# A change to a kernel

A Trainium2 kernel in raw Bass. Each change is traced through the code before it is run; then its result is given, and at the end why.

## The inputs

From the reference program:

~~~python
D_MODEL = 1024
BATCH = 1
SEQ = 512
DEPTH = 2
GRID_W = 64
MIX_WIDTH = 2 * D_MODEL
FOURIER_WIDTH = MIX_WIDTH // 2
N_FOURIER_GROUPS = 4
FOURIER_GROUP = FOURIER_WIDTH // N_FOURIER_GROUPS
ATTN_WIDTH = MIX_WIDTH - FOURIER_WIDTH
HEAD_DIM = 128
N_Q_HEADS = ATTN_WIDTH // HEAD_DIM
N_KV_HEADS = 2
Q_PER_KV = N_Q_HEADS // N_KV_HEADS
KV_WIDTH = N_KV_HEADS * HEAD_DIM
Q_BLOCK = 128
ROPE_THETA = 10000.0
ROPE_AXIS_DIM = HEAD_DIM // 2
RNN_WIDTH = MIX_WIDTH
N_RNN_BLOCKS = 16
RNN_BLOCK = RNN_WIDTH // N_RNN_BLOCKS
CONV_WIDTH = 4
CONV_LEFT = 2
RG_LRU_C = 8.0
NORM_EPS = 1e-6
EVEN_IN_WIDTH = 2 * FOURIER_WIDTH + ATTN_WIDTH + 2 * KV_WIDTH + ATTN_WIDTH
EVEN_SPLITS = (FOURIER_WIDTH,
               2 * FOURIER_WIDTH,
               2 * FOURIER_WIDTH + ATTN_WIDTH,
               2 * FOURIER_WIDTH + ATTN_WIDTH + KV_WIDTH,
               2 * FOURIER_WIDTH + ATTN_WIDTH + 2 * KV_WIDTH)
DEPTH_2 = 1
CHUNK = 64
EPS = 1e-6
GDN_HEADS = 8
GDN_DK = 128
def setup_inputs(seed=0):
    out = dict(first_inputs(seed))
    for name, value in second_inputs(seed + 1).items():
        if name != "x":
            out[name + "_2"] = value
    return out
def setup_inputs(seed=0):
    import zlib
    import numpy as np
    out = dict(_drawn_inputs(seed))
    spreads = {}
    factors = {'q_gain': 8.0,
     'k_gain': 4.675,
     'gate_a_b': 8.0,
     'gate_x_b': 5.785,
     'gdn_out_norm_w_2': 3.96,
     'hgrn_out_norm_w_2': 2.722,
     'norm_xattn_w_2': 5.196,
     'norm_mem_w_2': 5.15,
     'router_group_b_2': 64.0,
     'router_expert_b_2': 30.743,
     'final_norm_w_2': 7.628,
     'norm_ffn_w_2': 8.0}
    for name, (base, spread) in spreads.items():
        noise = np.random.default_rng([zlib.crc32(name.encode()), seed]).standard_normal(out[name].shape)
        drawn = base * np.exp(spread * noise) if base else spread * noise
        out[name] = jnp.asarray(drawn.astype(out[name].dtype))
    for name, factor in factors.items():
        out[name] = (out[name] * factor).astype(out[name].dtype)
    return out
~~~

## The kernel

This version passes the check below. Parts that the changes do not touch are left out, as marked.

~~~python
from contextlib import ExitStack
import numpy as np
import concourse.bass as bass
from concourse import mybir
F32 = mybir.dt.float32
F32R = mybir.dt.float32r
I32 = mybir.dt.int32
U32 = mybir.dt.uint32
ACT = mybir.ActivationFunctionType
ALU = mybir.AluOpType
AX = mybir.AxisListType
P = 128
SEQ = 512
NT = SEQ // P
D = 1024
KD = D // P
# ... lines 17 to 19 left out
GROUPS, GROUP = 4, 256
# ... lines 21 to 29 left out
NE = NG * EPG
FF = 512
BLK = 64
NRB = SEQ // BLK
OVER = 2 * SEQ // BLK - 1
BLOCKS = NE + OVER
RAW = 4
SPL = 2
UNIT = 4 * 512
def constants():
# ... lines 40 to 42 left out
    half = GROUP // 2
    out["c_dft_c"] = (np.concatenate([np.cos(ang)[:, :half + 1], np.sin(ang)[:, 1:half]], 1) / np.sqrt(GROUP)).astype(np.float32)
    s = np.arange(SEQ)
    half = SEQ // 2
    quarter = half // 2
    def turn(k, s):
        return 2.0 * np.pi * ((s[:, None] * k[None, :]) % SEQ) / SEQ
    even, odd = np.arange(0, half + 1, 2), np.arange(1, half, 2)
# ... lines 51 to 82 left out
def build(nc, io):
    ctx = ExitStack()
    sems = {}
    REUSED = {
# ... lines 87 to 118 left out
        "l2_var": ("qk_var", 1),
        "s_o": ("z_act", 18),
        "mg_hi": ("fw_hi", KD),
        "l2_sq": ("ix", 2 * RB),
        "l2_std": ("qk_std", 1),
        "g_act": ("lam_exp", 1),
        "g_ecum": ("lb_sig", 1),
        "s_ws": ("z_done", GROUPS),
        "s_ope": ("y_done", KD),
        "s_ds": ("fw_done", KD),
        "l2_ss": ("par_T", 4),
        "g_cum": ("gate_done", 4 * RB),
        "router_in": ("h_saved", 16),
        "last_in": ("h_back", 16),
        "late_in": ("dft_in", 96),
# ... lines 134 to 144 stand in the diff
        "hnT_pe": ("g_kvT", 2 * HEADS),
        "rt_taken": ("g_ready", 1),
        "rt_exp": ("l2_inv", 2),
        "rt_act": ("ab_act", 2),
        "summed": ("g_kv", 2 * HEADS),
        "g_intra": ("rg_a", 2 * RB),
        "g_decT": ("conv2_base", 3 * HEADS),
        "g_DT": ("conv_base", RB),
        "cum_out": ("rg_sqrt", 2 * RB // BATCH),
        "cum_saved": ("x_in1", 16),
        "cum_back": ("x_in2", 16),
        "l2_saved": ("x_in3", 16),
        "l2_back": ("x_in0", 16),
    }
    def after(name, n):
        return sem(name), (REUSED[name][1] + n if name in REUSED else n)
    def sem(name):
        if name in REUSED:
            name = REUSED[name][0]
        if name not in sems:
            sems[name] = ctx.enter_context(nc.semaphore(name))
        return sems[name]
    BASE = 16512
    cursor = [BASE]
    def place(name, shape, dtype=F32):
        n = int(np.prod(shape[1:])) * 4
        t = nc.alloc_sbuf_tensor_at(name, shape, dtype, offset=cursor[0])
# ... lines 172 to 181 left out
    def view(name, region, shape, dtype=F32, at=0):
        return nc.alloc_sbuf_tensor_at(name, shape, dtype, offset=regions + region * REG + at)
# ... lines 184 to 187 left out
    rope_at = cursor[0]
# ... lines 189 to 192 left out
    mark_a = place("mark_a", [P, 2])
# ... lines 194 to 196 left out
    psum = [ctx.enter_context(nc.psum_tensor(f"bank{b}", [P, 512], F32)) for b in range(8)]
    def dram(name, shape):
        return nc.dram_tensor(name, shape, F32, kind="Internal").ap()
    h_dram = dram("h_dram", [SEQ, D])
    hT_dram = nc.dram_tensor("hT_dram", [P, KD, SEQ], F32R, kind="Internal").ap()
    hn_dram = dram("hn_dram", [2 * SEQ + 1, D])
    r_dram = dram("r_dram", [SEQ, D])
    y_dram = dram("y_dram", [2 * SEQ + 1, D])
# ... lines 205 to 214 left out
    evac_total = {"A": 0, "D": 0}
    used_total = [0]
    def panel(srcs, evac, nj=4):
        us = [unit(s) for s in srcs]
        for u in us[:-1]:
            used_total[0] += 1
            u["free"] = ("unit_used", used_total[0])
        p = dict(units=[u["split"] for u in us], evac=evac, nj=nj, done=done_total[0], at=evac_total[evac])
        done_total[0] += nj
        evac_total[evac] += nj
        us[-1]["free"] = ("panel_done", done_total[0])
# ... lines 226 to 229 left out
    def two_panels(firsts, lasts, evac):
        us = [[unit(s) for s in srcs] for srcs in firsts]
        ends = [unit(s) for s in lasts]
        for u in us[0] + us[1]:
# ... lines 234 to 236 left out
        for head, end in zip(us, ends):
# ... lines 238 to 243 left out
    def wcol(w, c0, k0=0, rows=D):
# ... lines 245 to 249 left out
    C2 = [AB + 2 * HEADS + D * k for k in range(7)]
    pn = {}
    pn["f_in"] = [panel(wcol(even_in, c), "A") for c in (0, 512)]
    pn["f_gate"] = [panel(wcol(even_in, D + c), "A") for c in (0, 512)]
    pn["qkv"] = [panel(wcol(even_in, 2 * D + c), "A") for c in (0, 512, 1024)]
    pn["a_gate"] = [panel(wcol(even_in, 2 * D + 1536 + c), "A") for c in (0, 512)]
    pn["even_out"] = [panel(wcol(even_out, c, rows=2 * D), "D") for c in (0, 512)]
    pn["xr"], pn["r_gate"] = [], []
    for c in range(0, RNN, 512):
        pn["xr"] += [tall(odd_in, c, "D"), tall(odd_in, c + 256, "D")]
        pn["r_gate"] += [tall(odd_in, RNN + c, "A"), tall(odd_in, RNN + c + 256, "A")]
    oo = [wcol(odd_out, c, rows=RNN) for c in (0, 512)]
    pn["odd_out"] = two_panels([oo[0][:3], oo[1][:3]], [oo[0][3], oo[1][3]], "D")
    TALL = pn["xr"][0]
    OUT0 = panels[pn["odd_out"][0]]["units"][0]
    pn["qkv2"] = [tall(w2, c, "D") for c in range(0, AB, 256)]
    pn["og_a"] = [panel(wcol(w2, C2[0] + c), "A") for c in (0, 512)]
    pn["gate_a"] = [panel(wcol(w2, C2[5] + c), "A") for c in (0, 512)]
    pn["br_a"] = [panel(wcol(io["w_branch_a_2"][0], c), "D") for c in (0, 512)]
# ... lines 269 to 273 left out
    pn["br_b"] = [panel(wcol(io["w_branch_b_2"][0], c), "D") for c in (0, 512)]
    pn["mix_out"] = [panel(wcol(io["w_out_2"][0], c), "D") for c in (0, 512)]
    pn["xk"] = [panel(wcol(io["xattn_wkv_2"][0], c), "A") for c in (0, 512)]
    pn["xv"] = [panel(wcol(io["xattn_wkv_2"][0], D + c), "A", nj=MEM // P) for c in (0, 512)]
    pn["xq"] = [panel(wcol(io["xattn_wq_2"][0], c), "A") for c in (0, 512)]
    pn["xo"] = [panel(wcol(io["xattn_wo_2"][0], c), "D") for c in (0, 512)]
    resid = view("resid", 0, [P, NT, D])
    hT_hi, hT_lo = view("hT_hi", 1, [P, KD, SEQ], F32R), view("hT_lo", 2, [P, KD, SEQ], F32R)
    xs = view("xs", 3, [P, NT, D])
    prow = view("prow", 7, [P, 3, P], at=12288)
    normed = {"even": xs, "odd": view("xs_odd", 4, [P, NT, D]), "final": view("xs_final", 7, [P, NT, D]), "x": xs, "ffn": xs, "last": xs}
# ... lines 285 to 306 left out
    probs += [nc.alloc_sbuf_tensor_at(f"probs{2 + b}", [P, SEQ], F32, offset=rope_at + 2048 * b) for b in range(2)]
# ... lines 308 to 316 left out
    final_gain = view("final_gain", 3, [P, D])
# ... lines 318 to 334 left out
    og = view("og", 3, [P, NT, D])
# ... lines 336 to 342 left out
    hv = view("hv", 4, [P, NT, D])
# ... lines 344 to 348 left out
    mem_tok, mem_xs = view("mem_tok", 5, [P, MEM // P, D]), view("mem_xs", 5, [P, MEM // P, D], at=8192)
    memT_hi, memT_lo = view("memT_hi", 6, [P, KD, MEM], F32R), view("memT_lo", 6, [P, KD, MEM], F32R, at=8192)
    xqT, xkT = view("xqT", 3, [P, KD, SEQ]), view("xkT", 4, [P, KD, MEM])
    xv = view("xv", 4, [P, MEM // P, D], at=8192)
# ... lines 353 to 355 left out
    scan_mask = nc.alloc_sbuf_tensor_at("scan_mask", [P, SEQ], F32, offset=rope_at)
    out_norm = nc.alloc_sbuf_tensor_at("out_norm", [P, 2, HD], F32, offset=rope_at + 2048)
    gdn_par = nc.alloc_sbuf_tensor_at("gdn_par", [P, 2, HEADS], F32, offset=rope_at + 3072)
    hnT = view("hnT", 4, [P, KD, SEQ])
    ffn_gain = view("ffn_gain", 7, [P, D])
# ... lines 361 to 374 left out
    before = scratch("before", [P, NT + 1, NE])
# ... lines 376 to 386 left out
    tok_of = scratch("tok_of", [BLK, BLOCKS + 1], I32)
    over = scratch("over", [P, OVER + 1], I32)
    hot_r = view("hot_r", 5, [P, 2 * NT, BLK], at=6144)
    hot_b = view("hot_b", 5, [P, 2 * NT, BLOCKS + 1], at=4096)
    eraw = [raw[(len(units) + k) % RAW] for k in range(4)] + [view(f"eraw{k}", 2, [P, 4, 512], at=8192 * k) for k in range(2)]
    e_hi, e_lo = [], []
    for k in range(6):
        if k < 2:
            m = (len(split_of) + k) % SPL
            e_hi.append(w_hi[m])
            e_lo.append(w_lo[m])
        else:
            r = (1, 3, 4, 7)[k - 2]
            e_hi.append(view(f"e_hi{k}", r, [P, 4, 512], F32R))
            e_lo.append(view(f"e_lo{k}", r, [P, 4, 512], F32R, at=8192))
    xg = view("xg", 5, [BLK, D])
    bT = view("bT", 5, [P, KD, 2, BLK], F32R, at=4096)
    g_rows, u_rows = (view(n, 5, [P, FF // P, P], at=at) for n, at in (("g_rows", 8192), ("u_rows", 10240)))
    fold = view("fold", 5, [P, BLK], at=12288)
# ... lines 406 to 413 stand in the diff
    T0, T1, T2, T3 = 200, 232, 264, 296
    ABC, GG, BETA, NBETA, CUM, ECUM, EREST, SB, ELAST, PICK, DEC8 = 328, 392, 424, 456, 488, 520, 552, 584, 616, 648, 712
    qk_gain = small[:, ABC:ABC + 2 * HD].rearrange("p (k d) -> p k d", d=HD)
    def col(c, n=1):
        return small[:, c:c + n]
    def pcol(c, n=1):
        return par[:, c:c + n]
    def f32(ap):
        return ap.bitcast(F32)
    class Chain:
        def __init__(self, eng, name):
            self.eng, self.sem, self.n = eng, sem(name), 0
        def __call__(self, ins):
            self.n += 1
            ins.then_inc(self.sem, 1)
# ... lines 429 to 441 left out
    for k in range(RAW):
        slot = (len(units) + k) % RAW
        REUSED[f"e_in{k}"] = (f"raw_in{slot}", 16 * len(range(slot, len(units), RAW)))
# ... lines 445 to 471 left out
    def _(sp):
        x_rows = io["x"][0].rearrange("(t p) d -> p t d", p=P)
        def x_tiles(ts):
            for t in ts:
                sp.dma_start(resid[:, t], x_rows[:, t]).then_inc(sem(f"x_in{t}"), 16)
        sp.dma_start(ident, io["c_masks"][0]).then_inc(sem("first_in"), 16)
        sp.dma_start(prow[G_EVEN:G_EVEN + KD, 0], io["even_norm"][0].rearrange("(r p) -> r p", p=P)).then_inc(sem("first_in"), 16)
        x_tiles((0, 1))
        for u in units:
# ... lines 481 to 483 left out
            if n >= RAW:
                sp.wait_ge(sem("lo_done"), units[n - RAW]["split"] + 1)
# ... lines 486 to 488 left out
            sp.dma_start(dst, u["src"]).then_inc(sem(f"raw_in{s}"), 16)
# ... lines 490 to 495 left out
        def fetch(b, e, ks, first=False):
            for k in ks:
                if not first:
                    if k < 4:
                        sp.wait_ge(sem("gu_lo"), 4 * b + (k - 3))
                    else:
                        sp.wait_ge(sem("d_lo"), 2 * b + (k - 5))
                sp.dma_start(eraw[k][:], expert(e, k)).then_inc(sem(f"e_in{k}"), 16)
        GU, DN = range(4), (4, 5)
        for k in GU:
            u = units[len(units) - RAW + k]
            sp.wait_ge(sem("lo_done"), u["split"] + 1)
            fetch(0, 0, [k], True)
        together(sp, 20)
        fetch(0, 0, DN, True)
        fetch(1, 1, GU)
        with sp.Fori(1, NE - 1) as e:
            fetch(e + 1, e + 1, GU)
            fetch(e, e, DN)
        fetch(NE - 1, NE - 1, DN)
        together(sp, 23)
        n_over = sp.value_load(over[0:1, OVER:OVER + 1], min_val=0, max_val=OVER)
        with sp.If(n_over > 0):
            with sp.Fori(NE, BLOCKS) as b:
                e = sp.value_load(over[0:1, bass.ds(b - NE, 1)], min_val=0, max_val=NE - 1)
                fetch(b, e, GU)
                fetch(b, e, DN)
            sp.wait_ge(sem("y_saved"), 16 * BLOCKS)
# ... lines 524 to 530 stand in the diff
            sp.wait_ge(sem("norm_rows"), at_row("last", t))
            sp.dma_start(out[:, t], resid[:, t]).then_inc(sem("out_saved"), 16)
        sp.wait_ge(*after("out_saved", 16 * NT))
    def raw_arrived(eng, n):
        eng.wait_ge(sem(f"raw_in{n % RAW}"), 16 * (n // RAW + 1))
    @block.gpsimd
    def _(pool):
        def load(dst, src, name):
            pool.dma_start(dst, src).then_inc(sem(name), 16)
        def rows(r, k, src):
            n = src.shape[0]
            load(prow[r:r + n, k], src, "par_in")
        def vec(a):
            return a.rearrange("(r p) -> r p", p=P)
        rows(G_ODD, 0, vec(io["odd_norm"][0]))
        rows(G_MIX, 0, vec(io["norm_mix_w_2"][0]))
# ... lines 547 to 557 left out
        load(masks[:, 1:], io["c_masks"][1:].rearrange("k p n -> p k n"), "dft_in")
        load(tokid[:], io["c_tok"], "dft_in")
        load(dft_c[:], io["c_dft_c"].rearrange("(k p) n -> p k n", p=P), "dft_in")
        load(dft_s[:], io["c_dft_s"], "dft_in")
        load(dft_q[:], io["c_dft_q"], "dft_in")
        load(four_w[:], io["fourier_w"][0].rearrange("g (k p) e -> p (g k) e", p=P), "dft_in")
        load(rope[:], io["c_rope"].rearrange("r (t p) n -> p r t n", p=P), "rope_in")
        together(pool, 1)
        load(qk_gain[:, 0], io["q_gain"].to_broadcast([P, HD]), "gain_in")
        load(qk_gain[:, 1], io["k_gain"].to_broadcast([P, HD]), "gain_in")
        together(pool, 7)
        load(scan_mask[:], io["c_scan"], "late_in")
        load(out_norm[:, 0], io["gdn_out_norm_w_2"].to_broadcast([P, HD]), "late_in")
        load(out_norm[:, 1], io["hgrn_out_norm_w_2"].to_broadcast([P, HD]), "late_in")
        load(gdn_par[:, 0], io["gdn_a_log_2"].to_broadcast([P, HEADS]), "late_in")
        load(gdn_par[:, 1], io["gdn_dt_bias_2"].to_broadcast([P, HEADS]), "late_in")
        pool.wait_ge(sem("norm_rows"), at_row("odd", NT - 1))
        load(r_dram.rearrange("(t p) d -> p t d", p=P), resid[:], "resid_out")
        def gate_weights(blk):
            for g, w in enumerate(("gate_a_w", "gate_x_w")):
                load(gate_w[blk % 2][:, g], io[w][0][:, blk].rearrange("d c e -> c d e"), f"gates_in{blk % 2}")
# ... lines 579 to 588 left out
        load(resid[:], r_dram.rearrange("(t p) d -> p t d", p=P), "resid_back")
        load(final_gain[:], io["final_norm"].rearrange("(a d) -> a d", a=1).to_broadcast([P, D]), "final_in")
        pool.wait_ge(sem("norm_rows"), at_row("final", NT - 1))
        load(h_dram.rearrange("(t p) d -> p t d", p=P), resid[:], "h_saved")
        pool.wait_ge(sem("norm_lo"), feat_at["mix"] + KD)
        load(hT_dram, hT_lo[:], "hT_saved")
        pool.wait_ge(*after("h_saved", 16))
        load(w_ab[:], w2[:, AB:AB + 2 * HEADS].rearrange("(k p) n -> p k n", p=P), "w_ab_in")
# ... lines 597 to 604 left out
        for n in range(0, 2 * HEADS, 4):
# ... lines 606 to 608 left out
            for e in range(4):
                h, half = (n + e) // 2, e % 2
                q = qkvT[:, h, 256 * half:256 * half + 256].rearrange("p (c j) -> p c j", j=P)
# ... lines 612 to 622 left out
        together(pool, 13)
        load(hT_lo[:], hT_dram, "hT_back")
        pool.wait_ge(sem("y_T"), 2 * KD)
        load(resid[:], h_dram.rearrange("(t p) d -> p t d", p=P), "h_back")
        last = panels[pn["br_b"][-1]]
        pool.wait_ge(sem("panel_done"), last["done"] + last["nj"])
        load(mem_tok[:], io["mem_2"][0].rearrange("(t p) d -> p t d", p=P), "mem_in")
        together(pool, 21)
        load(ffn_gain[:], io["norm_ffn_w_2"].to_broadcast([P, D]), "router_in")
        load(w_router[:, :, 0:NG], io["router_group_w_2"][0].rearrange("(k p) n -> p k n", p=P), "router_in")
        load(w_router[:, :, NG:], io["router_expert_w_2"][0].rearrange("(k p) n -> p k n", p=P), "router_in")
        load(b_router[:, 0:NG], io["router_group_b_2"].to_broadcast([P, NG]), "router_in")
        load(b_router[:, NG:], io["router_expert_b_2"].to_broadcast([P, NE]), "router_in")
        pool.wait_ge(sem("norm_rows"), at_row("ffn", NT - 1))
        hn_at = hn_dram[0:2 * SEQ].rearrange("(a t p) d -> p a t d", p=P, t=NT)
# ... lines 638 to 643 stand in the diff
                pool.wait_ge(sem("x_T"), b)
            pool.indirect_dma_start(out=xg[:], out_offset=None, in_=hn_dram,
                                    in_offset=bass.IndirectOffsetOnAxis(ap=tok_of[:, b:b + 1], axis=0),
                                    bounds_check=2 * SEQ, oob_is_err=False).then_inc(sem("x_rows"), 16)
# ... lines 648 to 654 stand in the diff
        pool.wait_ge(sem("xg_clear"), 1)
        for b in range(NE):
            gather(b)
            if b >= 3:
                scatter(b - 3)
        for b in range(NE - 3, NE):
            scatter(b)
        n_over = pool.value_load(over[0:1, OVER:OVER + 1], min_val=0, max_val=OVER)
        with pool.If(n_over > 0):
# ... lines 664 to 671 stand in the diff
        def stage(wait=True):
            stage_n[0] += 1
            if wait:
                together(pe, stage_n[0])
        def gemm(ps, act_in, feature, ntok=SEQ):
            for p in ps:
                pan = panels[p]
                if p >= 2:
                    old = panels[p - 2]
                    pe.wait_ge(sem("evac_act" if old["evac"] == "A" else "evac_dve"), old["at"] + old["nj"])
                for ui, m in enumerate(pan["units"]):
                    pe.wait_ge(sem("lo_done"), m + 1)
                    last_unit = ui == len(pan["units"]) - 1
                    wh, wl = w_hi[m % SPL], w_lo[m % SPL]
                    for j in range(pan["nj"]):
# ... lines 687 to 710 left out
        def norm(name, after_panels=None):
# ... lines 712 to 715 left out
            for half, p in enumerate(after_panels):
                pe.wait_ge(sem("evac_dve"), panels[p]["at"] + panels[p]["nj"])
                for t in range(NT - 1):
                    turn(name, t, range(4 * half, 4 * half + 4))
# ... lines 720 to 731 left out
        pe.wait_ge(sem("first_in"), 32)
# ... lines 733 to 736 left out
        stage(wait=False)
# ... lines 738 to 778 left out
        stage(wait=False)
        pe.wait_ge(sem("y_mix"), 4)
        pe.wait_ge(sem("y_odd"), 4)
        gemm(pn["f_gate"][0:1], hT, True)
        pe.wait_ge(sem("y_mix"), KD)
# ... lines 784 to 793 left out
        stage(wait=False)
# ... lines 795 to 797 left out
        stage(wait=False)
# ... lines 799 to 848 left out
        stage(wait=False)
        norm("odd", pn["even_out"])
        stage(wait=False)
# ... lines 852 to 881 left out
        stage(wait=False)
# ... lines 883 to 916 left out
        stage(wait=False)
# ... lines 918 to 944 left out
        def two(e, b, at, f, inc=None):
# ... lines 946 to 949 left out
        def two_T(e, b, at, f, inc=None):
# ... lines 951 to 992 left out
        stage(wait=False)
# ... lines 994 to 1074 left out
        def branch(b, w_panels):
# ... lines 1076 to 1078 left out
            for half in range(2):
                last = panels[(pn["og_" + b] + gate)[1 + half]]
                pe.wait_ge(sem("evac_act"), last["at"] + last["nj"])
                for t in range(NT):
                    pe.wait_ge(sem("y_rows"), t + 1 + (NT if b == "b" else 0))
                    for f in range(4):
                        c = (4 * half + f) * P
                        tr = pe.transpose(psum[4 * (gate[1 - half] % 2) + f][:, t * P:t * P + P], o[:, t, c:c + P], ident)
# ... lines 1087 to 1096 left out
        stage(wait=False)
# ... lines 1098 to 1141 left out
        stage(wait=False)
# ... lines 1143 to 1147 left out
        stage(wait=False)
# ... lines 1149 to 1165 left out
        stage(wait=False)
# ... lines 1167 to 1202 left out
        stage(wait=False)
        first = 4 * (pn["xo"][0] % 2)
# ... lines 1205 to 1210 left out
        for half, p in enumerate(pn["xo"]):
            pe.wait_ge(sem("evac_dve"), panels[p]["at"] + panels[p]["nj"])
            for t in range(NT - 1):
                turn_ffn(t, range(4 * half, 4 * half + 4))
# ... lines 1215 to 1226 left out
        for n in range(2 * NT):
            mm = pe.matmul(psum[3][0:BLK, 0:BLOCKS + 1], hot_r[:, n], hot_b[:, n], start=n == 0, stop=n == 2 * NT - 1)
        mm.then_inc(sem("rt_pe"), 1)
        stage()
        def rows_T(b, first=False):
# ... lines 1232 to 1234 left out
            for f in range(KD):
                rows = xg[:, 512 * (f // 4) + f % 4:512 * (f // 4) + 512:4]
                out = psum[2][:, f * BLK:f * BLK + BLK]
                if f:
                    tr = pe.transpose(out, rows, ident[0:BLK, 0:BLK])
                else:
                    pe.matmul(out, rows, ident[0:BLK, 0:BLK], start=True, stop=True)
            tr.then_inc(sem("x_T"), 1)
        def gate_up(b, first=False):
            if not first:
                pe.wait_ge(sem("gu_out"), 2 * b)
            for u in range(4):
                if u == 0:
                    pe.wait_ge(sem("x_lo"), b + 1)
                pe.wait_ge(sem("gu_lo"), 4 * b + u + 1)
                for k in range(4):
                    f = 4 * (u % 2) + k
                    rows = bT[:, f].rearrange("p s r -> p (s r)")
                    pe.matmul(psum[u // 2][:], rows, e_hi[u][:, k], start=f == 0, stop=False)
                    mm = pe.matmul(psum[u // 2][:], rows, e_lo[u][:, k], start=False, stop=f == KD - 1)
                mm.then_inc(sem("gu_used"), 1)
        def acts_T(b, first=False):
            pe.wait_ge(sem("gu_out"), 2 * b + 2)
            if not first:
                pe.wait_ge(sem("e_prod"), b)
            for g, rows in enumerate((g_rows, u_rows)):
                for k in range(FF // P):
# ... lines 1262 to 1287 stand in the diff
            rows_T(e + 1)
# ... lines 1289 to 1297 stand in the diff
                rows_T(b)
                gate_up(b)
                acts_T(b)
                down(b)
    @block.scalar
    def _(act):
        stage_n = [0]
        next_hi = [0]
        def stage(wait=True):
            stage_n[0] += 1
            act.activation(mark_a[0:1, 0:1], mark_a[0:1, 1:2], ACT.Copy).then_inc(sem("act_stage"), 1)
            if wait:
                together(act, stage_n[0])
        def hi_to(m_end):
            while next_hi[0] < min(m_end, len(split_of)):
                m = next_hi[0]
# ... lines 1314 to 1319 left out
        def gemm(ps, evac, ahead=SPL):
# ... lines 1321 to 1326 left out
            if ahead:
# ... lines 1328 to 1330 left out
            hi_to(panels[ps[-1]]["units"][-1] + 1 + ahead)
# ... lines 1332 to 1337 left out
        def to(dst, func=ACT.Copy, **kw):
# ... lines 1339 to 1342 left out
        def root(name, t):
            act.wait_ge(sem("norm_var"), at_row(name, t))
            act.activation(col(RS + t), col(SS + t), ACT.Sqrt).then_inc(sem("norm_std"), 1)
# ... lines 1346 to 1351 left out
        def norm_T(name, g, hi, nt=NT):
            for f in range(KD):
                act.wait_ge(sem("norm_T"), feat_at[name] + (f | 1 if name == "mem" else f) + 1)
                bank = norm_bank(name, f)
                act.activation(hi[:, f], bank, ACT.Copy, scale=pcol(g + f)).then_inc(sem("norm_hi"), 1)
# ... lines 1357 to 1367 left out
        stage(wait=False)
# ... lines 1369 to 1378 left out
        stage(wait=False)
# ... lines 1380 to 1395 left out
        act.activation(col(ST, 40), col(ST, 40), ACT.Sqrt).then_inc(sem("qk_std"), 1)
        gemm(pn["a_gate"], to(lambda x, j: agate[:, 4 * x + j], ACT.Silu))
        stage(wait=False)
# ... lines 1399 to 1431 left out
        gemm(pn["even_out"], None, ahead=1)
        stage(wait=False)
        norm_rows("odd", resid, added=pn["even_out"][-1])
        norm_T("odd", G_ODD, hT_hi)
        stage(wait=False)
# ... lines 1437 to 1469 left out
        def roots(b):
            act.wait_ge(sem("rg_floor"), b + 1)
            quad = rt[:, BATCH * b % 8:BATCH * b % 8 + BATCH]
            act.activation(quad, quad, ACT.Sqrt).then_inc(sem("rg_sqrt"), 1)
# ... lines 1474 to 1477 left out
        first = panels[TALL]["units"][0]
# ... lines 1479 to 1506 left out
        stage(wait=False)
# ... lines 1508 to 1531 left out
        stage(wait=False)
# ... lines 1533 to 1550 left out
        def l2_root(a):
            act.wait_ge(*after("l2_var", a + 1))
            act.activation(l2_rows[a][:], l2_rows[a][:], ACT.Sqrt).then_inc(sem("l2_std"), 1)
# ... lines 1554 to 1563 left out
        def gbank(e, b, at=0, n=256):
# ... lines 1565 to 1627 left out
        stage(wait=False)
# ... lines 1629 to 1631 left out
        for n in range(0, 2 * HEADS, 4):
# ... lines 1633 to 1655 left out
            for e in EE:
                act.wait_ge(sem("g_uwpe"), n + e + 1)
                h, half = (n + e) // 2, e % 2
                act.activation(u_tok[:, 2 * half:2 * half + 2, h], gbank(e, 1), ACT.Copy).then_inc(sem("g_uw"), 1)
                act.activation(qkvT[:, HEADS + h, 256 * half:256 * half + 256], psum[2 * e + 1][:, 256:512], ACT.Copy).then_inc(sem("g_uw"), 1)
# ... lines 1661 to 1668 left out
        def branch(b, w_panels):
            act.wait_ge(sem("o_var"), 1 + (1 if b == "b" else 0))
            act.activation(col(ST, 32), col(ST, 32), ACT.Sqrt).then_inc(sem("o_std"), 1)
# ... lines 1672 to 1674 left out
            gemm(gate[0:1], to(lambda x, j: dst[:, j], ACT.Sigmoid), ahead=1)
# ... lines 1676 to 1681 left out
            gemm(w_panels, None, ahead=SPL if b == "a" else 1)
# ... lines 1683 to 1726 left out
        gemm(pn["mix_out"], None, ahead=1)
        stage(wait=False)
# ... lines 1729 to 1765 left out
        def gu_hi(b, us, first=False):
            for u in us:
                act.wait_ge(*after(f"e_in{u}", 16 * b + 16))
                if not first:
                    act.wait_ge(sem("gu_used"), 4 * b + (u - 3))
                act.activation(e_hi[u][:], eraw[u][:], ACT.Copy).then_inc(sem("gu_hi"), 1)
        stage(wait=False)
        norm_rows("ffn", resid, added=pn["xo"][-1])
        for f in range(0, KD, 2):
            act.wait_ge(*after("hnT_pe", f + 1))
            act.activation(hnT[:, f], psum[(4 * (pn["xo"][0] % 2) + f) % 8][:], ACT.Copy).then_inc(sem("hnT_act"), 1)
        gu_hi(0, range(3), True)
        act.wait_ge(*after("rt_exp", 1))
        act.activation(logits[:, :, 0:NG], logits[:, :, 0:NG], ACT.Exp).then_inc(sem("rt_act"), 1)
        act.wait_ge(*after("rt_exp", 2))
        act.activation(weight[:, 1], weight[:, 1], ACT.Exp).then_inc(sem("rt_act"), 1)
        stage()
        def d_hi(b, u, first=False):
            act.wait_ge(*after(f"e_in{4 + u}", 16 * b + 16))
# ... lines 1785 to 1790 stand in the diff
                act.wait_ge(sem("h_T"), b)
            act.activation((g_rows, u_rows)[g][:], psum[g][:].rearrange("r (p k) -> r k p", k=FF // P),
                           ACT.Copy).then_inc(sem("gu_out"), 1)
        def silu_of_gate(b, first=False):
            act.wait_ge(sem("h_T"), b + 1)
            if not first:
                act.wait_ge(sem("e_prod"), b)
            act.activation(silu_g[:], psum[4][:, 0:256].rearrange("p (k r) -> p k r", r=BLK), ACT.Silu).then_inc(sem("e_silu"), 1)
        def x_hi(b, first=False):
            act.wait_ge(sem("x_T"), b + 1)
            if not first:
                act.wait_ge(sem("gu_used"), 4 * b)
            act.activation(bT[:, :, 0], psum[2][:].rearrange("p (k r) -> p k r", r=BLK), ACT.Copy).then_inc(sem("x_hi"), 1)
        def h_hi(b, first=False):
            act.wait_ge(sem("e_prod"), b + 1)
            if not first:
                act.wait_ge(sem("d_used"), 2 * b)
            act.activation(aT_hi[:], act_h[:], ACT.Copy).then_inc(sem("h_hi"), 1)
        def y_half(b, u, first=False):
            act.wait_ge(sem("d_used"), 2 * b + 2)
            if not first:
                act.wait_ge(sem("y_saved"), 16 * b)
            act.activation(y_rows[:, 512 * u:512 * u + 512], psum[5 + u][0:BLK], ACT.Copy).then_inc(sem("y_out"), 1)
        def step(e, y=True, first=False, ahead=True, last_first=False):
            if ahead:
                gu_hi(e + 1, (0,))
            gu_out(e, 0, first)
            if ahead:
                gu_hi(e + 1, (1, 2))
            gu_out(e, 1, first)
            if ahead:
                x_hi(e + 1)
                gu_hi(e + 1, (3,))
            d_hi(e, 0, first)
            if y:
                y_half(e - 1, 0, last_first)
                y_half(e - 1, 1, last_first)
            silu_of_gate(e, first)
            d_hi(e, 1, first)
            h_hi(e, first)
        act.wait_ge(sem("hn_saved"), 16 * 3)
        gu_hi(0, (3,), True)
        x_hi(0, True)
        step(0, y=False, first=True)
# ... lines 1835 to 1845 stand in the diff
                gu_out(b, 0)
                gu_out(b, 1)
                silu_of_gate(b)
                for u in range(2):
                    d_hi(b, u)
                h_hi(b)
# ... lines 1852 to 1857 stand in the diff
    @block.vector
    def _(dve):
        own = Chain(dve, "dve_own")
        stage_n = [0]
        next_lo = [0]
        def stage(wait=True):
            stage_n[0] += 1
            dve.memset(mark_d[0:1, 0:1], 0.0).then_inc(sem("dve_stage"), 1)
            if wait:
                together(dve, stage_n[0])
        def lo_to(m_end):
            while next_lo[0] < min(m_end, len(split_of)):
                m = next_lo[0]
                dve.wait_ge(sem("hi_done"), m + 1)
                dve.tensor_tensor(w_lo[m % SPL][:], raw[split_of[m] % RAW][:], f32(w_hi[m % SPL][:]),
                                  ALU.subtract).then_inc(sem("lo_done"), 1)
                next_lo[0] += 1
        def gemm(ps, evac, ahead=SPL, before_last=None, read_last=True):
# ... lines 1876 to 1881 left out
            if ahead:
# ... lines 1883 to 1887 left out
            lo_to(panels[ps[-1]]["units"][-1] + 1 + ahead)
# ... lines 1889 to 1899 left out
        def variance(name, t):
            dve.wait_ge(sem("norm_ss"), at_row(name, t))
            dve.tensor_scalar(col(SS + t), col(SS + t), 1.0 / D, EPS, ALU.mult, ALU.add).then_inc(sem("norm_var"), 1)
# ... lines 1903 to 1919 left out
        def norm_T(name, g, hi, lo, nt=NT):
            for f in range(KD):
                dve.wait_ge(sem("norm_hi"), feat_at[name] + (f | 1 if name == "mem" else f) + 1)
                bank = norm_bank(name, f)
                dve.scalar_tensor_tensor(lo[:, f], bank, pcol(g + f), f32(hi[:, f]), ALU.mult, ALU.subtract).then_inc(sem("norm_lo"), 1)
# ... lines 1925 to 1936 left out
        own(dve.memset(mark_a[:], 0.0))
# ... lines 1938 to 1947 left out
        def fold_pair(g):
# ... lines 1949 to 1952 left out
            own(dve.tensor_tensor(t[:, :, HS + 1:SEQ], x[:, :, 1:HS], x[:, :, SEQ - 1:HS:-1], ALU.subtract))
# ... lines 1954 to 1957 left out
            own(dve.tensor_tensor(x[:, :, Q:HS], t[:, :, 0:Q], t[:, :, HS:Q:-1], ALU.subtract))
            own(dve.tensor_tensor(x[:, :, HS:HS + Q - 1], t[:, :, HS + 1:HS + Q], t[:, :, SEQ - 1:HS + Q:-1], ALU.add))
            own(dve.tensor_tensor(x[:, :, HS + Q:SEQ - 1], t[:, :, HS + 1:HS + Q], t[:, :, SEQ - 1:HS + Q:-1], ALU.subtract))
# ... lines 1961 to 1965 left out
        gemm(pn["f_in"], None, ahead=1, before_last=first_folds)
        stage(wait=False)
# ... lines 1968 to 1973 left out
        for i in range(KD):
# ... lines 1975 to 1979 left out
            dve.tensor_tensor(ymixT[:, i, minus], even, odd, ALU.subtract)
            dve.tensor_copy(ymixT[:, i, 0:SEQ:HS], psum[i][:, 0:HS + 1:HS]).then_inc(sem("y_mix"), 1)
        stage(wait=False)
        dve.wait_ge(sem("par_done"), 4)
        dve.scalar_tensor_tensor(col(T0, 32), pcol(LAM, 32), -1.0, pcol(LAM, 32), ALU.mult, ALU.max).then_inc(sem("lam_abs"), 1)
        dve.tensor_tensor(col(T2, 8), pcol(LB, 8), pcol(LB + 8, 8), ALU.subtract).then_inc(sem("lb_diff"), 1)
# ... lines 1986 to 1997 left out
        for i in range(KD):
            dve.wait_ge(sem("fw_hi"), i + 1)
            dve.tensor_tensor(mixf_lo[:, i], fgate[:, i], f32(mixf_hi[:, i]), ALU.subtract)
# ... lines 2001 to 2039 left out
        def head_lo(h):
            dve.wait_ge(sem("at_hi"), h + 1)
            dve.tensor_tensor(mixa_lo[:, h], agate[:, h], f32(mixa_hi[:, h]), ALU.subtract)
# ... lines 2043 to 2058 left out
        gemm(pn["even_out"], add_to(resid), ahead=1, read_last=False)
        stage(wait=False)
# ... lines 2061 to 2064 left out
        stage(wait=False)
# ... lines 2066 to 2095 left out
        def rnn_lo(k):
            dve.wait_ge(sem("rp_hi"), k + 1)
            dve.tensor_tensor(rp_lo[:, 4 * k:4 * k + 4], rgate[:, 4 * k:4 * k + 4], f32(rp_hi[:, 4 * k:4 * k + 4]),
                              ALU.subtract).then_inc(sem("rp_lo"), 1)
        first = panels[TALL]["units"][0]
# ... lines 2101 to 2119 left out
        stage(wait=False)
# ... lines 2121 to 2144 left out
        stage(wait=False)
# ... lines 2146 to 2199 left out
        def gbank(e, b, at=0):
# ... lines 2201 to 2227 left out
        for n in range(3 * HEADS // 2):
# ... lines 2229 to 2237 left out
            if n == 1:
                dve.wait_ge(sem("ab_hi"), 1)
                dve.tensor_tensor(wab_lo[:], w_ab[:], f32(wab_hi[:]), ALU.subtract).then_inc(sem("ab_lo"), 1)
# ... lines 2241 to 2259 left out
        stage(wait=False)
# ... lines 2261 to 2301 left out
        for t in range(NT):
            s_in, s_out = gstate[t % 2], gstate[(t + 1) % 2]
            for hg in range(2):
                hs = slice(4 * hg, 4 * hg + 4)
                if t:
                    dve.wait_ge(*after("s_ws", 2 * (t - 1) + hg + 1))
                    dve.wait_ge(*after("s_ds", 2 * (t - 1) + hg + 1))
                    dve.tensor_tensor(vnew[:, hs], u_tok[:, t, hs], psum[hg][:].rearrange("p (h d) -> p h d", d=P),
                                      ALU.subtract).then_inc(sem("s_v"), 1)
# ... lines 2311 to 2325 left out
        def branch(b, w_panels):
# ... lines 2327 to 2344 left out
            for t in range(NT):
                dve.tensor_tensor(o[:, t], o[:, t], og[:, t].rearrange("p (h d) -> p h d", d=HD), ALU.mult).then_inc(sem("y_rows"), 1)
            gate = pn["gate_" + b]
            gemm(gate[0:1], None, ahead=1)
            for f in range(KD):
# ... lines 2350 to 2352 left out
                dve.tensor_tensor(y_lo[:, f], psum[4 * (gate[1 - f // 4] % 2) + f % 4][:], f32(y_hi[:, f]), ALU.subtract).then_inc(sem("y_lo"), 1)
# ... lines 2354 to 2356 left out
            else:
# ... lines 2358 to 2361 left out
                def merged_lo(k):
                    dve.wait_ge(*after("mg_hi", k + 1))
                    dve.tensor_tensor(mg_lo[:, 4 * k:4 * k + 4], merged[:, 4 * k:4 * k + 4], f32(mg_hi[:, 4 * k:4 * k + 4]),
                                      ALU.subtract).then_inc(sem("mg_lo"), 1)
                gemm(w_panels, evac, ahead=1, before_last=lambda: merged_lo(0))
# ... lines 2367 to 2372 left out
        def scale_keys(hs):
# ... lines 2374 to 2376 left out
            for h in hs:
# ... lines 2378 to 2383 left out
                dve.tensor_tensor(cum, col(T0 + 8 * h, 8).unsqueeze(2).to_broadcast([P, SEQ // QC, QC]), cum, ALU.subtract).then_inc(sem("h_d"), 1)
# ... lines 2385 to 2430 left out
        gemm(pn["mix_out"], add_to(resid), ahead=1)
        stage(wait=False)
# ... lines 2433 to 2445 left out
        def xhead_lo(h):
            for c in range(2):
                dve.wait_ge(*after("xa_hi", 2 * h + c + 1))
                dve.tensor_tensor(xo_lo[:, 2 * h + c], psum[6 + c][:], f32(xo_hi[:, 2 * h + c]),
                                  ALU.subtract).then_inc(sem("xa_lo"), 1)
# ... lines 2451 to 2463 left out
        def gu_lo(b, us):
            for u in us:
                dve.wait_ge(sem("gu_hi"), 4 * b + u + 1)
                dve.tensor_tensor(e_lo[u][:], eraw[u][:], f32(e_hi[u][:]), ALU.subtract).then_inc(sem("gu_lo"), 1)
        stage(wait=False)
# ... lines 2469 to 2474 left out
        for a in range(2):
            own(dve.tensor_scalar(slot_id[:, a * NT:a * NT + NT], tokid[:], float(a * SEQ - NOBODY), None, ALU.add))
            own(dve.tensor_scalar(steps[:, a], iota[:, 1:NRB], float(BLK), 0.5 - a, ALU.mult, ALU.add))
        own(dve.tensor_scalar(row_end[:], ident[:, BLK - 1:BLK], float(2 * SEQ - NOBODY), float(NOBODY), ALU.mult, ALU.add))
        own(dve.memset(before[:, 0], 0.0))
        own(dve.tensor_tensor(fold[:], ident[:, 0:BLK], ident[:, BLK:P], ALU.add))
# ... lines 2481 to 2504 left out
        dve.tensor_tensor(logits[:, :, 0:NG], logits[:, :, 0:NG], bc(g_max, NG), ALU.subtract).then_inc(sem("rt_exp"), 1)
# ... lines 2506 to 2508 left out
        dve.tensor_tensor(weight[:, 1], v2, v1, ALU.subtract).then_inc(sem("rt_exp"), 1)
# ... lines 2510 to 2517 left out
        pos, _, first, further, r = per_t[0:5]
# ... lines 2519 to 2543 left out
        own.link(dve.tensor_tensor(start[:], total[:], extra[:], ALU.subtract))
# ... lines 2545 to 2547 left out
        own(dve.scalar_tensor_tensor(r[:], further[:], float(-BLK), pos[:], ALU.mult, ALU.add))
        own.link(dve.tensor_tensor(first[:], first[:], further[:], ALU.add))
        own.link(dve.scalar_tensor_tensor(first[:], first[:], NE - 1.0, eid[:], ALU.add, ALU.subtract))
        own.link(dve.scalar_tensor_tensor(first[:], further[:], 0.5, first[:], ALU.is_gt, ALU.mult))
        own.link(dve.tensor_tensor(first[:], first[:], eid[:], ALU.add))
        for hot, ids, n in ((hot_r, r, BLK), (hot_b, first, BLOCKS + 1)):
# ... lines 2554 to 2564 left out
        own.link(dve.tensor_scalar(tok_of[:], psum[3][0:BLK, 0:BLOCKS + 1], float(NOBODY), row_end[0:BLK], ALU.add, ALU.min))
        stage()
        def d_lo(b, us):
            for u in us:
                dve.wait_ge(sem("d_hi"), 2 * b + u + 1)
                dve.tensor_tensor(e_lo[4 + u][:], eraw[4 + u][:], f32(e_hi[4 + u][:]), ALU.subtract).then_inc(sem("d_lo"), 1)
        def product(b, first=False):
            dve.wait_ge(sem("e_silu"), b + 1)
            if not first:
                dve.wait_ge(sem("h_lo"), b)
            dve.tensor_tensor(act_h[:], psum[4][:, 256:512].rearrange("p (k r) -> p k r", r=BLK), silu_g[:],
                              ALU.mult).then_inc(sem("e_prod"), 1)
        def x_lo(b):
            dve.wait_ge(sem("x_hi"), b + 1)
            dve.tensor_tensor(bT[:, :, 1], psum[2][:].rearrange("p (k r) -> p k r", r=BLK), f32(bT[:, :, 0]),
                              ALU.subtract).then_inc(sem("x_lo"), 1)
        def h_lo(b):
            dve.wait_ge(sem("h_hi"), b + 1)
            dve.tensor_tensor(aT_lo[:], act_h[:], f32(aT_hi[:]), ALU.subtract).then_inc(sem("h_lo"), 1)
        gu_lo(0, (3,))
        x_lo(0)
        gu_lo(1, (0, 1, 2))
        x_lo(1)
        gu_lo(1, (3,))
        d_lo(0, (0,))
        product(0, True)
        d_lo(0, (1,))
        h_lo(0)
        with dve.Fori(1, NE - 1) as e:
            gu_lo(e + 1, (0, 1, 2))
            x_lo(e + 1)
            gu_lo(e + 1, (3,))
            d_lo(e, (0,))
# ... lines 2598 to 2607 stand in the diff
                gu_lo(b, range(4))
                x_lo(b)
                product(b)
                d_lo(b, range(2))
                h_lo(b)
        stage()
        dve.wait_ge(*after("last_in", 16))
# ... lines 2615 to 2620 stand in the diff
INPUTS = ["x", "even_norm", "even_w_in", "fourier_w", "q_gain", "k_gain", "even_w_out", "odd_norm", "odd_w_in",
          "conv_w", "conv_b", "gate_a_w", "gate_a_b", "gate_x_w", "gate_x_b", "rglru_lambda", "odd_w_out", "final_norm",
          "mem_2", "norm_mix_w_2", "w_in_2", "conv_w_2", "gdn_a_log_2", "gdn_dt_bias_2", "gdn_out_norm_w_2",
          "hgrn_lb_2", "hgrn_out_norm_w_2", "w_branch_a_2", "w_branch_b_2", "w_out_2", "norm_xattn_w_2",
          "norm_mem_w_2", "xattn_wq_2", "xattn_wkv_2", "xattn_wo_2", "norm_ffn_w_2", "router_group_w_2",
          "router_group_b_2", "router_expert_w_2", "router_expert_b_2", "expert_w_gate_2", "expert_w_up_2",
          "expert_w_down_2", "final_norm_w_2"]
def kernel(**inputs):
    from concourse import bacc
    from concourse.bass_utils import run_bass_kernel_spmd
    nc = bacc.Bacc("TRN2", target_bir_lowering=False, num_devices=1)
    arrays = {name: np.ascontiguousarray(inputs[name]) for name in INPUTS}
    arrays.update(constants())
    io = {name: nc.dram_tensor(name, a.shape, mybir.dt.from_np(a.dtype), kind="ExternalInput").ap()
          for name, a in arrays.items()}
    io["out"] = nc.dram_tensor("out", (1, SEQ, D), F32, kind="ExternalOutput").ap()
# ... lines 2637 to 2639 left out
~~~

## The check

Each version is built for the chip and then run in the instruction-level simulator with its race detector on. The run must end, and the outputs must be finite and agree with the reference within bounds. A version can fail by a data race, a semaphore race, a deadlock, NaN or inf, wrong values, a read of memory that it has not written, or a refusal by the build. The simulator fills memory that was never written with NaN and refuses most reads of bytes that still belong to an earlier tile.

## Change 1, to the kernel above

~~~diff
--- before.py
+++ after.py
@@ -134,11 +134,12 @@
         "out_saved": ("x_in0", 64),
         "final_in": ("rope_in", 16),
         "picked0": ("x_in0", 48),
-        "picked2": ("x_in1", 32),
-        "picked3": ("x_in2", 32),
+        "picked1": ("x_in1", 32),
+        "picked2": ("x_in2", 32),
+        "picked3": ("h_saved", 96),
         "e_in4": ("x_in3", 48),
         "mem_in": ("gain_in", 32),
-        "picked1": ("first_in", 32),
+        "picked01": ("first_in", 32),
         "hnT_act": ("rg_tanh", 2 * RB),
         "hnT_dve": ("rg_prod", RB),
         "rt_pe": ("ab_done", 2),
@@ -406,8 +407,10 @@
     silu_g, act_h = view("silu_g", 5, [P, FF // P, BLK], at=12544), view("act_h", 5, [P, FF // P, BLK], at=13568)
     aT_hi, aT_lo = view("aT_hi", 6, [P, FF // P, BLK], F32R), view("aT_lo", 6, [P, FF // P, BLK], F32R, at=2048)
     y_rows = view("y_rows", 6, [BLK, D], at=4096)
+    aT_last = view("aT_hi_last", 6, [P, FF // P, BLK], F32R, at=1024), view("aT_lo_last", 6, [P, FF // P, BLK], F32R, at=3072)
+    y_last = view("y_rows_last", 5, [BLK, D], at=8192)
     picked = [view(f"picked{t}", 1 + t // 2, [P, 2, D], at=8192 * (t % 2)) for t in range(NT)]
-    last_gain = view("last_gain", 4, [P, D])
+    last_gain = nc.alloc_sbuf_tensor_at("last_gain", [P, D], F32, offset=rope_at)
     G_EVEN, G_ODD, G_MIX, G_X, G_MEM, CONV_B, LB, LAM = 0, 8, 16, 24, 32, 40, 56, 72
     CONV_W, GATE_AB, GATE_XB, CONV2 = PAR1, PAR1 + 64, PAR1 + 96, PAR2
     SS, RS, DECAY, HALF, LBC, OML, ST, SUMS = 0, 4, 8, 40, 72, 80, 96, 136
@@ -524,7 +527,9 @@
         together(sp, 24)
         sp.wait_ge(sem("y_saved"), 16 * NE)
         y_at = y_dram[0:2 * SEQ].rearrange("(a t p) d -> p t a d", p=P, t=NT)
-        for t in range(NT):
+        for a in range(2):
+            sp.dma_start(picked[0][:, a], y_at[:, 0, a]).then_inc(sem(("picked0", "picked01")[a]), 16)
+        for t in (1, 2):
             sp.dma_start(picked[t][:], y_at[:, t]).then_inc(sem(f"picked{t}"), 16)
         out = io["out"][0].rearrange("(t p) d -> p t d", p=P)
         for t in range(NT):
@@ -638,6 +643,7 @@
         for a in range(2):
             load(hn_at[:, a], xs[:], "hn_saved")
         load(hn_dram[2 * SEQ:], xs[0:1, 0], "hn_saved")
+        load(last_gain[:], io["final_norm_w_2"].rearrange("(a d) -> a d", a=1).to_broadcast([P, D]), "last_in")
         pool.memset(xg[:], 0.0).then_inc(sem("xg_clear"), 1)
         def gather(b):
             if b:
@@ -648,7 +654,7 @@
         def scatter(b):
             pool.wait_ge(sem("y_out"), 2 * b + 2)
             pool.indirect_dma_start(out=y_dram, out_offset=bass.IndirectOffsetOnAxis(ap=tok_of[:, b:b + 1], axis=0),
-                                    in_=y_rows[:], in_offset=None,
+                                    in_=(y_last if b == NE - 1 else y_rows)[:], in_offset=None,
                                     bounds_check=2 * SEQ, oob_is_err=False).then_inc(sem("y_saved"), 16)
         together(pool, 23)
         pool.wait_ge(sem("hn_saved"), 16 * 3)
@@ -664,8 +670,11 @@
             for b in range(NE, BLOCKS):
                 gather(b)
                 scatter(b)
+            pool.wait_ge(sem("y_saved"), 16 * BLOCKS)
         together(pool, 24)
-        load(last_gain[:], io["final_norm_w_2"].rearrange("(a d) -> a d", a=1).to_broadcast([P, D]), "last_in")
+        pool.wait_ge(sem("y_saved"), 16 * NE)
+        pool.wait_ge(*after("summed", 1))
+        load(picked[3][:], y_dram[0:2 * SEQ].rearrange("(a t p) d -> p t a d", p=P, t=NT)[:, 3], "picked3")
     @block.tensor
     def _(pe):
         stage_n = [0]
@@ -1262,26 +1271,33 @@
                     c = (g * (FF // P) + k) * BLK
                     tr = pe.matmul(psum[4][:, c:c + BLK], rows[:, k], fold[:], start=True, stop=True)
             tr.then_inc(sem("h_T"), 1)
-        def down(b, first=False):
-            pe.wait_ge(sem("h_lo"), b + 1)
-            if not first:
-                pe.wait_ge(sem("y_out"), 2 * b)
+        def down_unit(b, u, aT, hi, lo, banks):
+            pe.wait_ge(sem("d_lo"), 2 * b + u + 1)
+            for k in (2 * u, 2 * u + 1):
+                for half in range(2):
+                    out, w = psum[banks[half]][0:BLK], 2 * (k % 2) + half
+                    pe.matmul(out, aT[0][:, k], hi[:, w], start=k == 0, stop=False)
+                    pe.matmul(out, aT[0][:, k], lo[:, w], start=False, stop=False)
+                    mm = pe.matmul(out, aT[1][:, k], hi[:, w], start=False, stop=k == 3)
+            mm.then_inc(sem("d_used"), 1)
+        def down(b, us=range(2), first=False):
+            if 0 in us:
+                pe.wait_ge(sem("h_lo"), b + 1)
+                if not first:
+                    pe.wait_ge(sem("y_out"), 2 * b)
+            for u in us:
+                down_unit(b, u, (aT_hi, aT_lo), e_hi[4 + u], e_lo[4 + u], (5, 6))
+        def last_down():
+            pe.wait_ge(sem("h_lo"), NE)
             for u in range(2):
-                pe.wait_ge(sem("d_lo"), 2 * b + u + 1)
-                for k in (2 * u, 2 * u + 1):
-                    for half in range(2):
-                        out, w = psum[5 + half][0:BLK], 2 * (k % 2) + half
-                        pe.matmul(out, aT_hi[:, k], e_hi[4 + u][:, w], start=k == 0, stop=False)
-                        pe.matmul(out, aT_hi[:, k], e_lo[4 + u][:, w], start=False, stop=False)
-                        mm = pe.matmul(out, aT_lo[:, k], e_hi[4 + u][:, w], start=False, stop=k == 3)
-                mm.then_inc(sem("d_used"), 1)
+                down_unit(NE - 1, u, aT_last, e_hi[u], e_lo[u], (3, 7))
         rows_T(0, True)
         gate_up(0, True)
         rows_T(1)
         acts_T(0, True)
         gate_up(1)
         rows_T(2)
-        down(0, True)
+        down(0, first=True)
         acts_T(1)
         with pe.Fori(2, NE - 1) as e:
             gate_up(e)
@@ -1289,9 +1305,10 @@
             down(e - 1)
             acts_T(e)
         gate_up(NE - 1)
-        down(NE - 2)
+        down(NE - 2, (0,))
         acts_T(NE - 1)
-        down(NE - 1)
+        down(NE - 2, (1,))
+        last_down()
         n_over = pe.value_load(over[0:1, OVER:OVER + 1], min_val=0, max_val=OVER)
         with pe.If(n_over > 0):
             with pe.Fori(NE, BLOCKS) as b:
@@ -1785,6 +1802,10 @@
             if not first:
                 act.wait_ge(sem("d_used"), 2 * b + (u - 1))
             act.activation(e_hi[4 + u][:], eraw[4 + u][:], ACT.Copy).then_inc(sem("d_hi"), 1)
+        def last_d_hi(u):
+            act.wait_ge(*after(f"e_in{4 + u}", 16 * NE))
+            act.wait_ge(sem("gu_used"), 4 * NE - 3 + u)
+            act.activation(e_hi[u][:], eraw[4 + u][:], ACT.Copy).then_inc(sem("d_hi"), 1)
         def gu_out(b, g, first=False):
             act.wait_ge(sem("gu_used"), 4 * b + 2 * g + 2)
             if not first:
@@ -1835,11 +1856,21 @@
         step(1, last_first=True)
         with act.Fori(2, NE - 1) as e:
             step(e)
-        step(NE - 1, ahead=False)
+        gu_out(NE - 1, 0)
+        gu_out(NE - 1, 1)
+        last_d_hi(0)
+        silu_of_gate(NE - 1)
+        act.wait_ge(sem("e_prod"), NE)
+        act.activation(aT_last[0][:], act_h[:], ACT.Copy).then_inc(sem("h_hi"), 1)
+        last_d_hi(1)
         for u in range(2):
-            y_half(NE - 1, u)
+            y_half(NE - 2, u)
+        act.wait_ge(sem("d_used"), 2 * NE)
+        act.activation(y_last[:, 0:512], psum[3][0:BLK], ACT.Copy).then_inc(sem("y_out"), 1)
         n_over = act.value_load(over[0:1, OVER:OVER + 1], min_val=0, max_val=OVER)
         with act.If(n_over > 0):
+            act.wait_ge(sem("d_used"), 2 * NE)
+            act.wait_ge(sem("y_saved"), 16 * NE)
             with act.Fori(NE, BLOCKS) as b:
                 gu_hi(b, range(4))
                 x_hi(b)
@@ -1852,6 +1883,7 @@
                 for u in range(2):
                     y_half(b, u)
         stage()
+        act.activation(mark_a[0:1, 0:1], mark_a[0:1, 1:2], ACT.Sqrt)
         for t in range(NT):
             act.wait_ge(*after("summed", t + 1))
             norm_rows("last", resid, (t,))
@@ -2598,10 +2630,16 @@
             product(e)
             d_lo(e, (1,))
             h_lo(e)
-        d_lo(NE - 1, (0,))
+        def last_d_lo(u):
+            dve.wait_ge(sem("d_hi"), 2 * NE - 1 + u)
+            dve.tensor_tensor(e_lo[u][:], eraw[4 + u][:], f32(e_hi[u][:]), ALU.subtract).then_inc(sem("d_lo"), 1)
+        last_d_lo(0)
         product(NE - 1)
-        d_lo(NE - 1, (1,))
-        h_lo(NE - 1)
+        dve.wait_ge(sem("h_hi"), NE)
+        dve.tensor_tensor(aT_last[1][:], act_h[:], f32(aT_last[0][:]), ALU.subtract).then_inc(sem("h_lo"), 1)
+        last_d_lo(1)
+        dve.wait_ge(sem("d_used"), 2 * NE)
+        dve.tensor_copy(y_last[:, 512:], psum[7][0:BLK]).then_inc(sem("y_out"), 1)
         n_over = dve.value_load(over[0:1, OVER:OVER + 1], min_val=0, max_val=OVER)
         with dve.If(n_over > 0):
             with dve.Fori(NE, BLOCKS) as b:
@@ -2615,6 +2653,8 @@
         def sum_up(t):
             dve.wait_ge(*after(f"picked{t}", 16))
             own.link(dve.scalar_tensor_tensor(resid[:, t], picked[t][:, 0], weight[:, 0, t:t + 1], resid[:, t], ALU.mult, ALU.add))
+            if t == 0:
+                dve.wait_ge(*after("picked01", 16))
             dve.scalar_tensor_tensor(resid[:, t], picked[t][:, 1], weight[:, 1, t:t + 1], resid[:, t], ALU.mult, ALU.add).then_inc(sem("summed"), 1)
         norm_rows("last", resid, add=sum_up, rows=resid, gain=last_gain)
     ctx.close()
~~~

### Trace

1. Hunks in diff order:
 - REUSED: `picked0..3`, `picked01` move among x_in0, x_in1, x_in2, h_saved and first_in.
 - Views: `aT_last` (region 6, at 1024 and 3072), `y_last` (region 5, at 8192), and `last_gain` at rope_at.
 - sync: picked[0] is loaded in two halves, then tiles 1 and 2.
 - gpsimd: early `last_gain` load, `scatter(NE-1)` from `y_last`, an extra y_saved wait in the overflow branch, and the picked[3] load after `summed` 1.
 - tensor: `down` is split and `last_down` uses banks 3 and 7 with e_hi/e_lo[0..1].
 - scalar: the last step is unrolled, one `y_last` half is written, and overflow waits plus a Sqrt are added.
 - vector: `last_d_lo`, the last aT_lo, the other `y_last` half with a `y_out` increment, and a `picked01` wait.

2. Semaphore bases. `router_in` starts at h_saved 16 and makes five loads, so it ends at 16+80 = 96, which matches `("h_saved", 96)`. `picked1` and `picked2` take the names and bases that picked2 and picked3 had; `picked01` takes old picked1's first_in 32. picked0 keeps x_in0 48, and out_saved begins at 64 after its one transfer of 16. The counts agree.

3. Region bytes. aT_hi is 4·64·4 = 1024 bytes, so aT_hi is 0–1024, the new hi 1024–2048, aT_lo 2048–3072, the new lo 3072–4096, and y_rows starts at 4096. Nothing overlaps. `y_last` is 8192–12288 in region 5, exactly g_rows plus u_rows; fold begins at 12288. Is g_rows still read when y_last is written? The writers wait `d_used` 2*NE. That needs `last_down`, which stands behind `acts_T(NE - 1)` and h_lo NE, whose chain runs through h_T. The last g_rows read is complete. In the overflow branch, `act.wait_ge(sem("y_saved"), 16 * NE)` precedes the next gu_out, so the scatter of y_last has ended.

4. Weight slots. `last_d_hi(u)` writes e_hi[u] after gu_used 4*NE-3+u. Unit u of expert NE-1 raises gu_used to 4(NE-1)+u+1 = 4NE-3+u, so all reads of e_hi[u] and e_lo[u] are done. `last_d_lo(u)` waits d_hi 2NE-1+u, the right count. DN of expert NE-1 reaches eraw[4+u] after d_lo 2(NE-1)+u-1+... by `2 * b + (k - 5)`: k=4 gives 2NE-3 and k=5 gives 2NE-2, meaning expert NE-2's subtractions have ended. Overflow gu_hi waits d_used 2*NE in the new line, so e_hi[0..1] are not overwritten under last_down.

5. PSUM. `last_down` starts banks 3 and 7 with `start=k == 0`. Bank 3's router product was read by `tok_of`, followed by a vector stage() and the tensor engine's own waiting stage; the printed expert loop uses 0, 1, 2, 4, 5, 6. The scalar engine then reads bank 3 and the vector engine bank 7, both after d_used 2NE. Different banks, so no collision.

6. Could the reordered tail deadlock? Tensor: gate_up(NE-1), down(NE-2, unit 0), acts_T(NE-1), down(NE-2, unit 1), last_down. Scalar: gu_out twice, last_d_hi(0), silu, h_hi, last_d_hi(1), y_half(NE-2). acts_T needs gu_out 2NE, which precedes everything else on the scalar queue. down(NE-2) needs y_out 2NE-4, from step(NE-2)'s y_half(NE-3). y_half(NE-2) needs d_used 2NE-2 and y_saved 16(NE-2), from scatter(NE-3). No cycle appears.

7. Who may meet the `y_out` waits? `scatter(b)` waits `sem("y_out"), 2 * b + 2`; for NE-2 that is 2NE-2. Before the change every increment came from the scalar engine's in-order y_half calls. Now the increments after 2NE-4 are scalar y_half(NE-2,0), y_half(NE-2,1), scalar y_last, and the vector engine's `dve.tensor_copy(y_last[:, 512:], psum[7][0:BLK]).then_inc(sem("y_out"), 1)`. Is the vector increment forced behind both y_half(NE-2)? Its only wait is d_used 2NE.

8. Following that wait back: d_used 2NE comes from `last_down`, which waits h_lo NE and d_lo 2NE. h_lo NE comes from the vector engine after h_hi NE. d_lo 2NE comes from last_d_lo(1) after d_hi 2NE, set by `last_d_hi(1)`. On the scalar queue `last_d_hi(1)` stands before `y_half(NE - 2, u)`. `last_down` has no y_out wait, unlike `down`, because its banks are its own. So nothing orders the vector increment after the two y_half calls.

9. A concrete schedule: y_half(NE-2,0) is held by `act.wait_ge(sem("y_saved"), 16 * b)` while scatter(NE-3) is slow. Meanwhile the tensor engine runs last_down and the vector engine increments y_out to 2NE-3. scatter(NE-3) ends, y_half(NE-2,0) brings 2NE-2, and scatter(NE-2) goes while the scalar engine is still writing `y_rows[:, 512:]`. The wait at 2NE-2 can be met by different increments, with a read of half-written y_rows behind it. In a usual schedule y_half may win, yet no wait makes it so.

10. Scatter ordering. Formerly y_half(NE-1) waited y_saved 16(NE-1) before scatter(NE-1). Now scatter(NE-1) waits only y_out 2NE. tok_of's last partition is clamped to row 2*SEQ by row_end, so both scatters may write that dump row of y_dram; the Trainium skill's DMA page says DMAs on one queue are not ordered without a completion wait. That is a second, later unordered pair whose data is not picked up, since picks read rows 0 to 2*SEQ-1.

11. Remaining places. `last_gain` at rope_at covers rope, scan_mask, out_norm, gdn_par and probs2/3; the load follows norm_rows ffn, after the attention work. The `scratch` placement is left out and is not guessed. picked[3] is loaded after stage 24, y_saved 16*NE and summed 1; sum_up(0) does not need picked3, so no cycle. sum_up(0) reads half 1 after `picked01`. The added Sqrt reads mark_a, memset to 0, and writes scratch only.

12. Weighing: addresses, counts and banks hold. The y_out semaphore gained a second, unordered incrementing engine before an intermediate wait on it, which is met before the scatter overlap of step 10. Forecast: a semaphore race on y_out, with a data race on y_dram or y_rows as the second possibility.

Verdict before the run: it fails with a semaphore race (chance of passing: 10 in 100).

### Result

The version failed with a semaphore race.

~~~text
SemaphoreRace: DVE (I-16188) increments semaphore 152:y_out from 62 to 63 and is not ordered after Pool (I-1287)'s wait for it >= 62, which can be met by Activation (I-12923) (incremented it to 61), Activation (I-12926) (incremented it to 62) and also by Activation (I-12923) (incremented it to 61) and this update: on hardware the wait may pass after either.
~~~

## Trying a fix

Steps 7 to 9 found it: DVE's 62-to-63 increment follows `psum[7]`; Pool's wait for 62 is `scatter(NE - 2)`, and Activation's 61 and 62 are `y_half(NE - 2, u)`. DVE must wait for 62. Step 10's dump-row overlap also needs a Pool wait for y_saved 496.

~~~diff
--- before.py
+++ after.py
@@ -653,4 +653,6 @@
                                     bounds_check=2 * SEQ, oob_is_err=False).then_inc(sem("x_rows"), 16)
         def scatter(b):
+            if b == NE - 1:
+                pool.wait_ge(sem("y_saved"), 16 * b)
             pool.wait_ge(sem("y_out"), 2 * b + 2)
             pool.indirect_dma_start(out=y_dram, out_offset=bass.IndirectOffsetOnAxis(ap=tok_of[:, b:b + 1], axis=0),
@@ -2640,4 +2642,5 @@
         last_d_lo(1)
         dve.wait_ge(sem("d_used"), 2 * NE)
+        dve.wait_ge(sem("y_out"), 2 * NE - 2)
         dve.tensor_copy(y_last[:, 512:], psum[7][0:BLK]).then_inc(sem("y_out"), 1)
         n_over = dve.value_load(over[0:1, OVER:OVER + 1], min_val=0, max_val=OVER)
~~~

DVE's increment now follows both counted y_half increments, and Activation's own y_last increment follows them in its queue. Neither y_half needs later DVE work, so no cycle is visible. The Pool wait counts scatters 0 to 30, all issued earlier, and separates the last two writes to row 2*SEQ. Totals stay unchanged. The main risk is a second fault in the relocated gain, the split picks or a left-out line. Chance of passing: 85 in 100.

The patched version passed the check.

The run confirms the two waits together, in the simulator, not on a chip. The `y_out` wait cures the fault. "DVE must wait for 62" is too strong: a semaphore of its own, awaited by `scatter(NE - 1)`, would also do, with the counts awaited on `y_out` from that scatter on lowered by one. The vector copy loses its overlap with `y_half(NE - 2, u)`, and the last block's scatter its overlap with `scatter(NE - 2)`. The `y_out` wait was not tested without that second wait, so the run does not prove that the second was needed.

## Why change 1 failed

The rule, from the message, is that a wait for a count must not be meetable by different sets of increments. An increment that the wait did not count is safe when it is ordered after the wait or after the increments that the wait counted. Before the change the scalar engine alone raised `y_out`, in order. On a chip an early vector increment could let the scatter read `y_rows[:, 512:]` while it is being written (not run).

The trace in hindsight. The forecast was right. Steps 7 to 9 decided it and hold: with NE = 32, step 9's 2NE-3 and 2NE-2 are 61 and 62. Step 10's second doubt is not named by the message; the patched version adds `pool.wait_ge(sem("y_saved"), 16 * b)` for it, so the passing run does not show whether the check would have refused that pair. Step 11 left the unprinted `scratch` placement open. The same run supports steps 2 to 6 in the simulator only.

To carry over. When part of a producer's work moves to a second engine, check every intermediate wait on the semaphore both now increment: the new increment is safe when it is ordered after each earlier wait or after the increments that wait counts, or has its own semaphore.
